# A change to a kernel

A Trainium2 kernel in Tile. Each change is traced through the code before it is run; then its result is given, and at the end why.

## The inputs

From the reference program:

~~~python
D_MODEL = 1024
BATCH = 1
SEQ = 256
DEPTH = 2
MLSTM_INNER = 2 * D_MODEL
MLSTM_HEADS = 4
MLSTM_HEAD_DIM = MLSTM_INNER // MLSTM_HEADS
MLSTM_CONV = 4
QKV_BLOCK = 4
MLSTM_CHUNK = 128
S5_GROUP = 16
S5_GROUPS = D_MODEL // S5_GROUP
S5_STATE = 64
S5_CHUNK = 128
DT_MIN = 0.001
DT_MAX = 0.1
D_FF = 2816
N_EXPERTS = 8
TOP_K = 2
N_EVEN = (DEPTH + 1) // 2
N_ODD = DEPTH // 2
DEEPNORM_ALPHA = (2 * DEPTH) ** 0.25
DEEPNORM_BETA = (8 * DEPTH) ** -0.25
LN_EPS = 1e-5
GRID_W = 64
CTX_LEN = 256
N_MIXERS = 3
EPS = 1e-6
ROPE_BASE = 10000.0
Q_BLOCK = 128
N_MOD = 6
MLA_HEADS = 8
MLA_NOPE = 128
MLA_ROPE = 64
MLA_V = 128
MLA_Q_RANK = 384
MLA_KV_RANK = 256
HG_HEADS = 8
HG_DK = D_MODEL // HG_HEADS
HG_DV = D_MODEL // HG_HEADS
HG_CHUNK = 64
DF_HEADS = 8
DF_DQK = D_MODEL // (2 * DF_HEADS)
DF_DV = 2 * DF_DQK
D_FF_2 = -(-(8 * D_MODEL) // (3 * 256)) * 256
N_MLA = (DEPTH + N_MIXERS - 1) // N_MIXERS
N_HG = (DEPTH + N_MIXERS - 2) // N_MIXERS
N_DF = DEPTH // N_MIXERS
def setup_inputs(seed=0):
    out = dict(first_inputs(seed))
    for name, value in second_inputs(seed + 1).items():
        if name != "x":
            out[name + "_2"] = value
    return out
def setup_inputs(seed=0):
    import zlib
    import numpy as np
    out = dict(_drawn_inputs(seed))
    spreads = {}
    factors = {'ada_b': 3.279,
     'ln_mix_g': 2.729,
     'ln_mix_b': 2.83,
     'ln_ffn_g': 2.924,
     'ln_ffn_b': 2.824,
     'mlstm_conv_b': 6.962,
     'mlstm_norm_w': 8.0,
     'mlstm_skip': 8.0,
     's5_lambda_re': 64.0,
     's5_lambda_im': 40.512,
     's5_b_re': 64.0,
     's5_b_im': 64.0,
     's5_c_re': 46.016,
     's5_c_im': 64.0,
     's5_log_dt': 55.424,
     's5_b_glu': 6.132,
     'norm1_w_2': 7.053,
     'norm2_w_2': 6.452,
     'mla_q_norm_w_2': 8.0,
     'mla_kv_norm_w_2': 8.0,
     'mla_qn_w_2': 8.0,
     'mla_qr_w_2': 8.0,
     'mla_kn_w_2': 8.0,
     'mla_kr_w_2': 8.0,
     'hg_o_norm_w_2': 27.082}
    for name, (base, spread) in spreads.items():
        noise = np.random.default_rng([zlib.crc32(name.encode()), seed]).standard_normal(out[name].shape)
        drawn = base * np.exp(spread * noise) if base else spread * noise
        out[name] = jnp.asarray(drawn.astype(out[name].dtype))
    for name, factor in factors.items():
        out[name] = (out[name] * factor).astype(out[name].dtype)
    return out
~~~

## The kernel

This version passes the check below. Parts that the changes do not touch are left out, as marked.

~~~python
import math
from contextlib import ExitStack
import numpy as np
import concourse.bass as bass
import concourse.tile as tile
from concourse import mybir
F32 = mybir.dt.float32
FR = mybir.dt.float32r
I32 = mybir.dt.int32
U32 = mybir.dt.uint32
AF = mybir.ActivationFunctionType
OP = mybir.AluOpType
AX = mybir.AxisListType
PSUM = bass.MemoryType.PSUM
P = 128
D = 1024
T = 256
NT = 2
KD = 8
FF = 2816
KF = 22
NE = 8
# ... lines 23 to 68 left out
    oh = np.zeros((4, 4, P), f)
    for h in range(4):
        oh[h, h] = 1.0
# ... lines 72 to 212 left out
class Ring:
    def __init__(self, K, pre, raw, half, dma):
        self.K, self.pre, self.raw, self.half, self.dma = K, pre, raw, half, dma
    def load(self, src, shape):
        K = self.K
# ... lines 218 to 220 left out
    def split(self, src, shape):
        K = self.K
        h = K.wp.tile([P] + list(shape), FR, name=self.pre + "wh", tag=self.pre + "wh", bufs=self.half)
        l = K.wp.tile([P] + list(shape), FR, name=self.pre + "wl", tag=self.pre + "wl", bufs=self.half)
        K.split(h, l, src)
        return h, l
class Kern:
    def __init__(self, tc, A, cats, ctx, dbg=None):
        self.tc, self.nc, self.A, self.cats, self.ctx = tc, tc.nc, A, cats, ctx
        self.dbg = dbg or {}
        self.E = {}
        self.cp = ctx.enter_context(tc.tile_pool(name="cp", bufs=1))
        self.wp = ctx.enter_context(tc.tile_pool(name="wp", bufs=1))
        self.xp = ctx.enter_context(tc.tile_pool(name="xp", bufs=1))
        self.rp = ctx.enter_context(tc.tile_pool(name="rp", bufs=1))
        self.dp = ctx.enter_context(tc.tile_pool(name="dp", bufs=1, space=bass.MemoryType.DRAM))
# ... lines 237 to 242 stand in the diff
        t = pool.tile([P, n], F32, name=name)
# ... lines 244 to 251 left out
    def psum(self, name="mm", bufs=None):
        return self.ps.tile([P, 512], F32, name=name, tag="mm", bufs=self.n_ps)
# ... lines 254 to 256 left out
    def split(self, h, l, src):
        self.nc.scalar.copy(h, src)
        self.nc.vector.tensor_sub(l, src, h.bitcast(F32))
# ... lines 260 to 264 left out
    def rsqrt(self, v, n, pool):
        V = self.nc.vector
        t = pool.tile([P, n], I32, name="rq_t", tag="rq_t", bufs=2)
        V.tensor_scalar(t, v.bitcast(I32), 1, None, op0=OP.logical_shift_right)
# ... lines 269 to 273 left out
        for i in range(4):
            V.tensor_tensor(a, y, y, op=OP.mult)
            V.tensor_tensor(a, a, v, op=OP.mult)
            V.tensor_scalar(a, a, -0.5, 1.5, op0=OP.mult, op1=OP.add)
# ... lines 278 to 283 stand in the diff
        for m in range(2):
# ... lines 285 to 290 stand in the diff
        k = 0
        for src, per in units:
            raw = self.ring.load(src, [per, n])
            step = max(1, 1024 // n)
            for a in range(0, per, step):
                b = min(per, a + step)
                h, l = self.ring.split(raw[:, a:b], [b - a, n])
                for kk in range(b - a):
                    for t in range(nt):
                        ts = slice(t * P, (t + 1) * P)
# ... lines 301 to 306 stand in the diff
        raw = self.ring.load(src, [per, 512])
        for a in range(0, per, 2):
            h, l = self.ring.split(raw[:, a:a + 2], [2, 512])
            for kk in range(2):
                k = a + kk
# ... lines 312 to 317 stand in the diff
            p = self.psum("tp")
# ... lines 319 to 339 left out
        return self.rp.tile([P, D], F32, name=name, tag="row", bufs=self.n_row)
    def row_load(self, vec):
        t = self.row("rowl")
        self.nc.gpsimd.dma_start(t, bass.AP(tensor=vec.tensor, offset=vec.offset, ap=[[0, P], [1, D]]))
        return t
    def ada_init(self):
        nc, CC = self.nc, self.CC
        self.cs = self.cp.tile([P, KD, 32], F32, name="cs")
        nc.vector.memset(self.cs, 0.0)
        for j, c in enumerate(("c", "c2", "cc")):
            nc.scalar.activation(self.cs[:, :, j], CC[c], AF.Silu)
# ... lines 351 to 357 stand in the diff
        for _ in range(min(n, len(self.ada_todo))):
            l, ch, hf = self.ada_todo.pop(0)
            c0, c1 = (0, 1) if l < 2 else (1, 3) if l == 2 or ch < 2 else (1, 2)
            w = c1 - c0
            n_ = 2 * ch + hf
            p = self.psum("ada")
            for kh in range(2):
                raw = self.ring.load(self.A[f"ada{l}"][n_, kh], [4, 512])
                for j in range(4):
                    nc.tensor.matmul(p[32 * j:32 * j + 32], lhsT=self.cs[:, 4 * kh + j, :], rhs=raw[:, j],
# ... lines 368 to 395 stand in the diff
    def gate(self, l, ch, i=0):
        self.ada_until(l, ch)
        return self.row_load(self.gates[l, ch][i:i + 1])
    def fold(self, l, ch, i):
        V = self.nc.vector
        sh, sc = self.mod(l, ch), self.mod(l, ch + 1)
# ... lines 402 to 408 left out
        sh, sc = self.mod(l + 2, ch, i), self.mod(l + 2, ch + 1, i)
# ... lines 410 to 415 left out
        for hf in range(2):
# ... lines 417 to 424 left out
        nc.scalar.activation(r, r, AF.Identity, bias=nb, scale=z)
# ... lines 426 to 431 left out
        return self.xp.tile([P, NT, D], F32, name=name, tag="x", bufs=2)
# ... lines 433 to 441 left out
    def mlstm(self, uh, ul, evac_out, before_out):
        nc, tc, A, C = self.nc, self.tc, self.A, self.C
        V, S, Te = nc.vector, nc.scalar, nc.tensor
        with ExitStack() as st:
            mp = st.enter_context(tc.tile_pool(name="ml", bufs=1))
            M = self.load_cat("cml", mp)
            def proj(n, h):
                w = mp.tile([P, 4, P], F32, name="W" + n)
                nc.gpsimd.tensor_tensor(
                    w.rearrange("p m (b o) -> p m b o", o=4),
                    M["w" + n][:, 4 * h:4 * h + 4, None, :].to_broadcast([P, 4, 32, 4]),
                    C["mask4"].rearrange("p (b o) -> p b o", o=4)[:, None].to_broadcast([P, 4, 32, 4]), op=OP.mult)
                return w
# ... lines 455 to 461 stand in the diff
                        M["t" + n][:, m, None, :].to_broadcast([P, 32, 4]),
                        C["mask4"].rearrange("p (b o) -> p b o", o=4), op=OP.mult)
# ... lines 464 to 471 left out
            for u in range(8):
                def ev(p, u=u):
                    nc.any.tensor_copy(xm[:, 2 * u:2 * u + 2], p)
# ... lines 475 to 481 stand in the diff
                        V.scalar_tensor_tensor(xa[:, d:], xm[:, m, :T - d], M["cw"][:, m, j:j + 1], xa[:, d:],
                                               op0=OP.mult, op1=OP.add)
                    S.activation(xc[:, m], xa, AF.Silu)
            pg = self.psum("pg")
            for i in range(32):
                j = i % 4
# ... lines 488 to 494 stand in the diff
            Te.matmul(pi[:4, T:], lhsT=C["selF"], rhs=ga, start=True, stop=True)
# ... lines 496 to 513 left out
            for t in range(NT):
                ts = slice(t * P, (t + 1) * P)
                Te.transpose(pc[:, 8 * t:8 * t + 4], a[:, ts], C["ident"][:4, :4])
                Te.transpose(pc[:, 8 * t + 4:8 * t + 8], b[:, ts], C["ident"][:4, :4])
            col = mp.tile([P, NT, 2, 4], F32, name="col")
# ... lines 519 to 528 stand in the diff
                    for g in range(2):
# ... lines 530 to 535 left out
                for t in range(NT):
                    p = self.psum("v")
                    for i in range(4):
                        m = 4 * h + i
# ... lines 540 to 558 stand in the diff
                S.activation(dm, dm, AF.Exp)
                psc = self.psum("psc")
                for i in range(4):
                    Te.matmul(psc[:, 0:T], lhsT=kT[:, i, 0:P], rhs=qT[:, i, :], start=(i == 0), stop=(i == 3))
# ... lines 563 to 568 stand in the diff
                Te.matmul(pd[:, 1:2], lhsT=dm[:, P:T], rhs=one, start=True, stop=False)
                Te.matmul(pd[:, 1:2], lhsT=dm[:, T:384], rhs=one, start=False, stop=True)
                pn = [self.psum("pn") for _ in range(NT)]
                Te.matmul(pn[0], lhsT=dm[:, 0:P], rhs=v[:, 0], start=True, stop=True)
                Te.matmul(pn[1], lhsT=dm[:, P:T], rhs=v[:, 0], start=True, stop=False)
                Te.matmul(pn[1], lhsT=dm[:, T:384], rhs=v[:, 1], start=False, stop=True)
                sc = mp.tile([P, 6, NT], F32, name="sc", bufs=2)
# ... lines 576 to 588 left out
                V.tensor_scalar(vv, vv, LN_EPS, None, op0=OP.add)
# ... lines 590 to 608 stand in the diff
                    evac_out(t, hf, acc[hf][t])
    def swiglu(self, uh, ul, w13, w2, w2t, evac_out):
        nc, tc = self.nc, self.tc
        with ExitStack() as st:
            fp = st.enter_context(tc.tile_pool(name="ff", bufs=1))
            acc = [[self.psum("acc") for _ in range(NT)] for _ in range(2)]
            def up(g):
                per = min(4, KF - 4 * g)
                hh = fp.tile([P, 4, T], FR, name="hh", bufs=2)
                hl = fp.tile([P, 4, T], FR, name="hl", bufs=2)
                for i in range(per):
                    def ev(p, i=i):
                        sg = fp.tile([P, T], F32, name="sg", bufs=3)
                        nc.scalar.activation(sg, p[:, 0], AF.Silu)
                        nc.vector.tensor_tensor(sg, sg, p[:, 1], op=OP.mult)
                        self.split(hh[:, i], hl[:, i], sg)
                    self.lin_ws(w13[4 * g + i], uh, ul, KD, ev)
                    yield hh, hl, per
            def down(g, hh, hl, per):
                for hf in range(2):
                    src = w2[hf, g] if per == 4 else w2t[hf, 0]
                    self.acc_xs(src, hh, hl, acc[hf], g == 0, per < 4, per)
# ... lines 631 to 642 left out
        V, S = nc.vector, nc.scalar
        k = cos
        V.tensor_scalar(k, ph, 1.0 / (2 * math.pi), 12582912.0, op0=OP.mult, op1=OP.add)
        V.tensor_scalar(k, k, 12582912.0, None, op0=OP.subtract)
# ... lines 647 to 650 left out
        S.activation(cos, cos, AF.Sin, bias=self.halfpi, scale=-1.0)
        S.activation(sin, ph, AF.Sin)
    def s5_prep(self, sp):
        V, S = self.nc.vector, self.nc.scalar
        K = self.K5 = self.load_cat("cs5", sp)
# ... lines 656 to 684 left out
        V.tensor_tensor(den, den, t0, op=OP.add)
# ... lines 686 to 688 left out
        V.tensor_tensor(t0, t0, t1, op=OP.add)
        V.tensor_tensor(kr, t0, den, op=OP.mult)
        V.tensor_tensor(t0, pi[:, 1], K["lr"], op=OP.mult)
        V.tensor_tensor(t1, am, K["li"], op=OP.mult)
        V.tensor_tensor(t0, t0, t1, op=OP.subtract)
        V.tensor_tensor(ki, t0, den, op=OP.mult)
# ... lines 695 to 704 left out
        V.tensor_scalar(th4, th, 4.0, None, op0=OP.mult)
# ... lines 706 to 723 left out
        nc, C, K, sp = self.nc, self.C, self.K5, self.sp
        V, S, Te = nc.vector, nc.scalar, nc.tensor
# ... lines 726 to 768 left out
        V, S, Te, Po = nc.vector, nc.scalar, nc.tensor, nc.gpsimd
# ... lines 770 to 835 left out
    def glu(self, gh, gl, evac_out):
        nc, A = self.nc, self.A
        V, S = nc.vector, nc.scalar
        bv, bg = self.row_load(A["glub"][0]), self.row_load(A["glub"][1])
        st = ExitStack()
        gp = st.enter_context(self.tc.tile_pool(name="glu", bufs=2))
        for c in range(4):
            def ev(t, p, c=c):
                f = slice(256 * c, 256 * c + 256)
                sg = gp.tile([P, 256], F32, name="glu_g")
                V.tensor_tensor(sg, p[:, 256:], bg[:, f], op=OP.add)
                S.activation(sg, sg, AF.Sigmoid)
                vl = gp.tile([P, 256], F32, name="glu_v")
                V.tensor_tensor(vl, p[:, :256], bv[:, f], op=OP.add)
                V.tensor_tensor(vl, vl, sg, op=OP.mult)
                evac_out(t, f, vl)
            self.lin_xs([(A["glu"][c, kh], 4) for kh in range(2)], gh, gl, KD, NT, ev)
        st.close()
    def moe(self, n, G, B, after_u, acc):
        nc, tc, A, C = self.nc, self.tc, self.A, self.C
        V, S, Te, Po = nc.vector, nc.scalar, nc.tensor, nc.gpsimd
        with ExitStack() as st:
            mp = st.enter_context(tc.tile_pool(name="moe", bufs=1))
            K = self.load_cat("cmoe", mp)
# ... lines 860 to 870 left out
            sel = mp.tile([P, NT, NE], F32, name="sel")
# ... lines 872 to 880 left out
                c1 = mp.tile([P, NE, NE], F32, name="c1", bufs=2)
# ... lines 882 to 916 left out
                oh = mp.tile([P, NT, 2, P], FR, name="oh", tag="oh", bufs=1)
# ... lines 918 to 924 left out
            def gather(oh, n):
                w = n * P
                xh = mp.tile([P, KD, 2 * P], FR, name="xh", tag="xh", bufs=2)
                xl = mp.tile([P, KD, 2 * P], FR, name="xl", tag="xl", bufs=2)
                for kk in range(0, KD, 2):
                    p = self.psum("gx")
                    for j in range(2):
                        k = kk + j
                        for t in range(NT):
                            for c, src in enumerate((th_, tl_)):
                                Te.matmul(p[:, j * T:j * T + w], lhsT=src[:, t, k * P:(k + 1) * P],
                                          rhs=oh[:, t, :n].rearrange("p a b -> p (a b)"),
# ... lines 937 to 994 stand in the diff
            over = nc.values_load(mxi[0:1, 0:1], min_val=0, max_val=T,
                                  skip_runtime_bounds_check_because="a count of at most 256 tokens")
            with tc.If(over > P):
# ... lines 998 to 1009 stand in the diff
        nc.scalar.dma_start(x, A["x"].rearrange("(t p) d -> p t d", p=P))
        sh, sc = self.mod(0, 0), self.mod(0, 1)
        uh, ul = self.uT()
        self.affine_T([x[:, t] for t in range(NT)], sc, sh, uh, ul)
# ... lines 1014 to 1020 left out
        uh, ul = self.uT()
# ... lines 1022 to 1025 left out
        r2 = self.xtile("r")
        s5s = ExitStack()
        sp = s5s.enter_context(self.tc.tile_pool(name="s5w", bufs=1))
# ... lines 1029 to 1048 left out
        acc = self.xtile("acc")
# ... lines 1050 to 1060 left out
        sq = pool.tile([P, 512], F32, name="sq", tag="sq", bufs=1)
# ... lines 1062 to 1077 left out
    def add_gated(self, x, gate):
        nc = self.nc
        def ev(t, hf, p):
            s = slice(hf * 512, (hf + 1) * 512)
            tmp = self.xp.tile([P, 512], F32, name="gtd", tag="ada_acc", bufs=2)
            nc.vector.tensor_tensor(tmp, p, gate[:, s], op=OP.mult)
            nc.vector.tensor_tensor(x[:, t, s], x[:, t, s], tmp, op=OP.add)
        return ev
    def rope(self, dst, src, t, nh, pool):
        V = self.nc.vector
# ... lines 1088 to 1094 stand in the diff
        tv = tmp.rearrange("p h (x f d) -> p h x f d", x=2, f=2)
        kv = K["sin"][:, t].rearrange("p (x f d) -> p x f d", x=2, f=2)
# ... lines 1097 to 1100 left out
        V.tensor_tensor(dst, dst, tmp, op=OP.add)
    def mla_project(self, uh, ul, pool, q, k, v, k0, rope):
        nc, A, C, K = self.nc, self.A, self.C, self.KA
        V, S, Te, Po = nc.vector, nc.scalar, nc.tensor, nc.gpsimd
        cqh = pool.tile([P, 3, T], FR, name="cqh", tag="cqh", bufs=1)
        cql = pool.tile([P, 3, T], FR, name="cql", tag="cql", bufs=1)
        ckh = pool.tile([P, 2, T], FR, name="ckh", tag="ckh", bufs=1)
        ckl = pool.tile([P, 2, T], FR, name="ckl", tag="ckl", bufs=1)
        pa = [self.psum("pa") for _ in range(NT)]
        pb = [self.psum("pb") for _ in range(NT)]
        for g in range(4):
            raw = self.ring.load(A["a_in"][g], [2, 704])
            for kk in range(2):
                h, l = self.ring.split(raw[:, kk], [704])
                kx = 2 * g + kk
                for t in range(NT):
# ... lines 1117 to 1136 stand in the diff
            self.split(cqh[:, :, ts], cql[:, :, ts], p[:, :384].rearrange("p (k t) -> p k t", k=3))
            p = self.psum("cT")
            for i in range(2):
                Te.transpose(p[:, i * P:(i + 1) * P], cn[:, 384 + i * P:384 + (i + 1) * P], C["ident"])
# ... lines 1141 to 1152 left out
            nc.any.tensor_copy(k[2][64:128, ks], p[64:128, :P])
        def heads(t, p, dst, off, ks, wcol):
            sq = pool.tile([P, 512], F32, name="sq", tag="sq", bufs=1)
            S.activation(sq[:, :512], p, AF.Square)
# ... lines 1157 to 1168 stand in the diff
            s8 = pool.tile([P, 8], F32, name="s8", tag="s8", bufs=2)
            V.reduce_sum(s8, sq[:, :512].rearrange("p (h d) -> p h d", h=8), axis=AX.X)
            z = self.rms(s8, 8, 64.0, pool)
            r1 = pool.tile([P, 8, 64], F32, name="r1", tag="r1", bufs=1)
            V.tensor_tensor(r1, p.rearrange("p (h d) -> p h d", h=8), z[:, :, None].to_broadcast([P, 8, 64]), op=OP.mult)
# ... lines 1174 to 1197 stand in the diff
        scale = 1.0 / math.sqrt(192.0)
        nk = n // P
        es, pts = {}, {}
        def scores(h, t):
            ts = slice(t * P, (t + 1) * P)
            p = self.psum("s")
            Te.matmul(p[:, :n], lhsT=q[0][:, h, ts], rhs=k[0][:, h, :n], start=True, stop=False)
            Te.matmul(p[:, :n], lhsT=q[1][:, h // 2, ts], rhs=k[1 + h % 2][:, :n], start=False, stop=True)
# ... lines 1206 to 1212 stand in the diff
        def turn(h, t):
            ts = slice(t * P, (t + 1) * P)
            if t == 0:
                pts[h] = pool.tile([P, 4, T], F32, name="pt", tag="pt", bufs=2)
            p = self.psum("pT")
            for j in range(nk):
                Te.transpose(p[:, j * P:(j + 1) * P], es[h, t][:, j * P:(j + 1) * P], C["ident"])
            nc.any.tensor_copy(pts[h][:, :nk, ts], p[:, :n].rearrange("p (j t) -> p j t", j=nk))
        def out(h):
            p = self.psum("o")
            for j in range(nk):
                Te.matmul(p[:, :T], lhsT=vs(j)[:, h * P:(h + 1) * P], rhs=pts[h][:, j], start=(j == 0), stop=(j == nk - 1))
            self.split(oh[:, h], ol[:, h], p[:, :T])
# ... lines 1226 to 1236 left out
        for hf in range(2):
            self.lin_xs([(w[hf, i], 4) for i in range(2)], oh, ol, KD, NT, lambda t, p, hf=hf: ev(t, hf, p))
    def mla_layer(self, x, xc):
        nc, tc, A = self.nc, self.tc, self.A
# ... lines 1241 to 1245 left out
            kn = ap.tile([P, 8, 512], F32, name="kn")
# ... lines 1247 to 1256 left out
                q = (ap.tile([P, 8, T], F32, name="qn", tag="qn", bufs=1), ap.tile([P, 4, T], F32, name="qr", tag="qr", bufs=1))
# ... lines 1258 to 1274 left out
        nc, K = self.nc, self.KH
        V, S = nc.vector, nc.scalar
# ... lines 1277 to 1280 left out
        S.activation(e, a, AF.Exp, scale=-1.0)
        S.activation(e, e, AF.Ln, bias=1.0)
        V.scalar_tensor_tensor(lnl, d, 0.0, e, op0=OP.min, op1=OP.subtract)
        V.tensor_scalar(d, d, -1.0, None, op0=OP.mult)
        V.scalar_tensor_tensor(ln1, d, 0.0, e, op0=OP.min, op1=OP.subtract)
        V.tensor_tensor(dif, ln1, lnl, op=OP.subtract)
# ... lines 1287 to 1289 left out
        V, S, Po = nc.vector, nc.scalar, nc.gpsimd
        o = 8 * dr + 4 * hg
        bc = lambda a: a[:, o:o + 4, None].to_broadcast([P, 4, T])
        e = hp.tile([P, 4, T], F32, name="ge", tag="h_Qt", bufs=2)
        S.activation(e, z, AF.Abs)
        S.activation(e, e, AF.Exp, scale=-1.0)
        S.activation(e, e, AF.Ln, bias=1.0)
        V.scalar_tensor_tensor(e, z, 0.0, e, op0=OP.min, op1=OP.subtract)
        V.tensor_tensor(z, e, z, op=OP.subtract)
        Po.tensor_tensor(z, z, bc(self.ln1), op=OP.add)
        S.activation(k, z, AF.Exp)
        V.tensor_tensor(e, e, bc(self.ldif), op=OP.add)
        S.activation(z, e, AF.Abs)
        S.activation(z, z, AF.Exp, scale=-1.0)
        S.activation(z, z, AF.Ln, bias=1.0)
        V.scalar_tensor_tensor(lf, e, 0.0, z, op0=OP.max, op1=OP.add)
        Po.tensor_tensor(lf, lf, bc(self.lnl), op=OP.add)
    def hg_in(self, part, hg, uh, ul, dst, func=None):
        nc = self.nc
        for u in range(2):
            def ev(p, u=u):
                o = dst[:, 2 * u:2 * u + 2]
                if func is None:
                    nc.any.tensor_copy(o, p)
                else:
                    nc.scalar.activation(o, p, func)
            self.lin_ws(self.A["h_in"][part, 2 * hg + u], uh, ul, KD, ev)
    def hg_ctx(self, uh, ul, Sf, Sb, hp):
        nc, C, A = self.nc, self.C, self.A
        V, S, Te, Po = nc.vector, nc.scalar, nc.tensor, nc.gpsimd
        K = self.load_cat("chc", hp)
# ... lines 1321 to 1352 left out
        nc, C, K, A = self.nc, self.C, self.KH, self.A
        V, S, Te, Po = nc.vector, nc.scalar, nc.tensor, nc.gpsimd
        acc = [[self.psum("acc") for _ in range(NT)] for _ in range(2)]
# ... lines 1356 to 1441 left out
                ho = hp.tile([P, 4, P], F32, name="ho", tag="hho", bufs=1)
# ... lines 1443 to 1446 left out
        for hf in range(2):
# ... lines 1448 to 1450 left out
        nc, tc, A = self.nc, self.tc, self.A
# ... lines 1452 to 1472 left out
        uh, ul = self.uT()
# ... lines 1474 to 1476 left out
        nc, A = self.nc, self.A
# ... lines 1478 to 1483 left out
def build(tc, A, cats, out, dbg=None, only2=False):
    with ExitStack() as ctx:
        K = Kern(tc, A, cats, ctx, dbg)
        K.n_row = 4
        K.CC = K.load_cat("ccd", K.cp)
# ... lines 1489 to 1502 left out
    A = {n: nc.dram_tensor(n, a.shape, F32, kind="ExternalInput").ap() for n, a in arrays.items()}
# ... lines 1504 to 1508 left out
~~~

## The check

Each version is built for the chip and then run in the instruction-level simulator with its race detector on. The run must end, and the outputs must be finite and agree with the reference within bounds. A version can fail by a data race, a semaphore race, a deadlock, NaN or inf, wrong values, a read of memory that it has not written, or a refusal by the build. The simulator fills memory that was never written with NaN and refuses most reads of bytes that still belong to an earlier tile. Tile gives a tile its slot at its first write; tiles of one tag take their slots in the order in which the code first writes them, while other ready work may be reordered; a deadlock over slots is found when the kernel is built.

## Change 1, to the kernel above

~~~diff
--- before.py
+++ after.py
@@ -237,6 +237,7 @@
         self.ps = ctx.enter_context(tc.tile_pool(name="ps", bufs=1, space=PSUM))
         self.ring = Ring(self, "", 3, 3, self.nc.sync)
         self.n_ps = 8
+        self.now, self.later, self.ticking = 0, [], False
         self.C = self.load_cat("cst", self.cp)
     def load_cat(self, name, pool, dma=None):
         n = self.A[name].shape[1]
@@ -278,6 +279,22 @@
             V.tensor_tensor(z, y, a, op=OP.mult)
             y = z
         return z
+    def defer(self, fn, d=1):
+        self.later.append((self.now + d, fn))
+    def tick(self):
+        self.now += 1
+        if self.ticking:
+            return
+        self.ticking = True
+        while True:
+            due = sorted((w, i) for i, (w, _) in enumerate(self.later) if w <= self.now)
+            if not due:
+                break
+            self.later.pop(due[0][1])[1]()
+        self.ticking = False
+    def flush(self):
+        while self.later:
+            self.tick()
     def lin_ws(self, unit, Xh, Xl, kt, evac):
         raw = self.ring.load(unit, [2, kt, P])
         p = self.psum()
@@ -285,6 +302,7 @@
             h, l = self.ring.split(raw[:, m], [kt, P])
             for k in range(kt):
                 self.mm3(p[:, m * T:(m + 1) * T], h[:, k], l[:, k], Xh[:, k], Xl[:, k], k == 0, k == kt - 1)
+        self.tick()
         evac(p.rearrange("p (m t) -> p m t", m=2))
     def lin_xs(self, units, Xh, Xl, kt, nt, evac, n=512):
         ps = [self.psum() for _ in range(nt)]
@@ -301,6 +319,7 @@
                         self.mm3(ps[t][:, :n], Xh[:, k, ts], Xl[:, k, ts], h[:, kk], l[:, kk], k == 0, k == kt - 1)
                     k += 1
         assert k == kt
+        self.tick()
         for t in range(nt):
             evac(t, ps[t])
     def acc_xs(self, src, Xh, Xl, ps, first, last, per=4):
@@ -312,6 +331,7 @@
                 for t, p in enumerate(ps):
                     ts = slice(t * P, (t + 1) * P)
                     self.mm3(p, Xh[:, k, ts], Xl[:, k, ts], h[:, kk], l[:, kk], first and k == 0, last and k == per - 1)
+        self.tick()
     def affine_T(self, srcs, G, B, dh, dl=None):
         nc = self.nc
         for kk in range(0, KD, 2):
@@ -351,7 +371,7 @@
         self.ab = CC["b"].rearrange("p (l c k) -> p l c k", l=4, c=6)
         for ch in (1, 4):
             nc.vector.tensor_scalar(self.ab[:, :, ch], self.ab[:, :, ch], 1.0, None, op0=OP.add)
-        self.mods, self.gates = {}, {}
+        self.mods, self.gates, self.ada_fin = {}, {}, []
         self.ada_todo = [(l, ch, hf) for l in range(4) for ch in range(6) for hf in range(2)]
     def ada_pump(self, n):
         nc = self.nc
@@ -368,28 +388,40 @@
                                      start=(kh == 0), stop=(kh == 1), tile_position=(0, 32 * j))
             acc = self.xp.tile([P, 512], F32, name="ada_acc", tag="ada_acc", bufs=2)
             nc.any.tensor_copy(acc, p)
-            q = self.psum("adb")
-            if ch % 3 < 2:
-                if hf == 0:
-                    self.mods[l, ch] = self.cp.tile([P, KD, w], F32, name=f"mod{l}{ch}")
-                for k in range(4):
-                    nc.tensor.matmul(q[:, k * w:(k + 1) * w], lhsT=acc[:, k * P:(k + 1) * P], rhs=self.C["sel"][:, c0:c1],
-                                     start=True, stop=True)
-                ks = slice(4 * hf, 4 * hf + 4)
-                nc.vector.tensor_tensor(self.mods[l, ch][:, ks], q[:, :4 * w].rearrange("p (k w) -> p k w", k=4),
-                                        self.ab[:, l, ch, ks, None].to_broadcast([P, 4, w]), op=OP.add)
-            else:
-                if hf == 0:
-                    self.gates[l, ch] = self.dp.tile([w, D], F32, name=f"gate{l}{ch}")
-                nc.tensor.matmul(q[:w], lhsT=self.C["sel"][:, c0:c1], rhs=acc, start=True, stop=True)
-                b = self.A["adab"][l:l + 1, n_ * 512:(n_ + 1) * 512]
-                bt = self.xp.tile([2, 512], F32, name="ada_bt", tag="ada_bt", bufs=2)
-                nc.gpsimd.dma_start(bt[:w], bass.AP(tensor=b.tensor, offset=b.offset, ap=[[0, w], [1, 512]]))
-                nc.vector.scalar_tensor_tensor(bt[:w], q[:w], 1.0 if l < 2 else 0.0, bt[:w], op0=OP.add, op1=OP.add)
-                nc.gpsimd.dma_start(self.gates[l, ch][:, hf * 512:(hf + 1) * 512], bt[:w])
+            if len(self.ada_fin) == 2:
+                self.ada_finish()
+            self.ada_fin.append((l, ch, hf, c0, w, acc))
+            self.defer(self.ada_finish)
+    def ada_finish(self):
+        nc = self.nc
+        if not self.ada_fin:
+            return
+        l, ch, hf, c0, w, acc = self.ada_fin.pop(0)
+        q = self.psum("adb")
+        sel = self.C["sel"][:, c0:c0 + w]
+        if ch % 3 < 2:
+            if hf == 0:
+                self.mods[l, ch] = self.cp.tile([P, KD, w], F32, name=f"mod{l}{ch}")
+            for k in range(4):
+                nc.tensor.matmul(q[:, k * w:(k + 1) * w], lhsT=acc[:, k * P:(k + 1) * P], rhs=sel, start=True, stop=True)
+            ks = slice(4 * hf, 4 * hf + 4)
+            nc.vector.tensor_tensor(self.mods[l, ch][:, ks], q[:, :4 * w].rearrange("p (k w) -> p k w", k=4),
+                                    self.ab[:, l, ch, ks, None].to_broadcast([P, 4, w]), op=OP.add)
+            return
+        if hf == 0:
+            self.gates[l, ch] = self.dp.tile([w, D], F32, name=f"gate{l}{ch}")
+        nc.tensor.matmul(q[:w], lhsT=sel, rhs=acc, start=True, stop=True)
+        n = 2 * ch + hf
+        b = self.A["adab"][l:l + 1, n * 512:(n + 1) * 512]
+        bt = self.xp.tile([2, 512], F32, name="ada_bt", tag="ada_bt", bufs=2)
+        nc.gpsimd.dma_start(bt[:w], bass.AP(tensor=b.tensor, offset=b.offset, ap=[[0, w], [1, 512]]))
+        nc.vector.scalar_tensor_tensor(bt[:w], q[:w], 1.0 if l < 2 else 0.0, bt[:w], op0=OP.add, op1=OP.add)
+        nc.gpsimd.dma_start(self.gates[l, ch][:, hf * 512:(hf + 1) * 512], bt[:w])
     def ada_until(self, l, ch):
         while self.ada_todo and self.ada_todo[0] <= (l, ch, 1):
             self.ada_pump(1)
+        while self.ada_fin and self.ada_fin[0][:2] <= (l, ch):
+            self.ada_finish()
     def mod(self, l, ch, i=0):
         self.ada_until(l, ch)
         return self.mods[l, ch][:, :, i]
@@ -455,7 +487,7 @@
             G = mp.tile([P, 32, 32], F32, name="G")
             V.memset(G, 0.0)
             for m in range(16):
-                td = mp.tile([P, 3, P], F32, name="td", bufs=1)
+                td = mp.tile([P, 3, P], F32, name="td", tag="hn", bufs=2)
                 for j, n in enumerate("qkv"):
                     nc.gpsimd.tensor_tensor(
                         td[:, j].rearrange("p (b o) -> p b o", o=4),
@@ -475,7 +507,7 @@
                 self.lin_ws(A["w_in"][u], uh, ul, KD, ev)
                 self.ada_pump(1)
                 for m in (2 * u, 2 * u + 1):
-                    xa = mp.tile([P, T], F32, name="xa", bufs=2)
+                    xa = mp.tile([P, T], F32, name="xa", tag="dm", bufs=2)
                     S.activation(xa, xm[:, m], AF.Identity, bias=M["cb"][:, m:m + 1], scale=M["cw"][:, m, 3:4])
                     for j in range(3):
                         d = 3 - j
@@ -488,7 +520,7 @@
                 src = xc[:, i] if i < 16 else xm[:, i - 16]
                 Te.matmul(pg[32 * j:32 * j + 32, :T], lhsT=G[:, i], rhs=src, start=(i < 4), stop=(i >= 28),
                           tile_position=(0, 32 * j))
-            ga = mp.tile([P, T], F32, name="ga")
+            ga = mp.tile([P, T], F32, name="ga", tag="ho", bufs=1)
             V.tensor_copy(ga, pg[:, :T])
             pi = self.psum("pi")
             Te.matmul(pi[:4, :T], lhsT=C["selI"], rhs=ga, start=True, stop=True)
@@ -519,10 +551,16 @@
             V.tensor_copy(col, pc[:, :16])
             self.dump("ml_col", col)
             acc = [[self.psum("acc") for _ in range(NT)] for _ in range(2)]
-            for h in range(4):
+            st_ = {}
+            def z_unit(h, u):
+                if u == 0:
+                    st_["nz", h] = mp.tile([P, 4, T], F32, name="nz", bufs=2)
+                nz = st_["nz", h]
+                def ev(p):
+                    S.activation(nz[:, 2 * u:2 * u + 2], p, AF.Silu)
+                self.lin_ws(A["w_in"][8 + 2 * h + u], uh, ul, KD, ev)
+            def qkv(h):
                 W = {n: proj(n, h) for n in "qkv"}
-                hTh = mp.tile([P, 4, T], FR, name="hTh")
-                hTl = mp.tile([P, 4, T], FR, name="hTl")
                 qT = mp.tile([P, 4, T], F32, name="qT", bufs=1)
                 kT = mp.tile([P, 4, T], F32, name="kT", bufs=1)
                 for n, dst in (("q", qT), ("k", kT)):
@@ -540,19 +578,17 @@
                         Te.matmul(p[:, i * P:(i + 1) * P], lhsT=xm[:, m, t * P:(t + 1) * P], rhs=W["v"][:, i],
                                   start=True, stop=True)
                     nc.any.tensor_copy(v[:, t], p)
-                nz = mp.tile([P, 4, T], F32, name="nz", bufs=1)
-                for u in range(2):
-                    def ev(p, u=u):
-                        S.activation(nz[:, 2 * u:2 * u + 2], p, AF.Silu)
-                    self.lin_ws(A["w_in"][8 + 2 * h + u], uh, ul, KD, ev)
-                    self.ada_pump(1)
+                nz = st_["nz", h]
                 for i in range(4):
                     m = 4 * h + i
                     V.scalar_tensor_tensor(xc[:, m], xc[:, m], M["sk"][:, m:m + 1], nz[:, i], op0=OP.mult, op1=OP.mult)
                     V.tensor_scalar(nz[:, i], nz[:, i], M["nw"][:, m:m + 1], None, op0=OP.mult)
+                st_["qkv", h] = qT, kT, v
+            def scores(h):
+                qT, kT, v = st_["qkv", h]
                 pm = self.psum("pm")
                 Te.matmul(pm[:, :T], lhsT=C["oneh"][:, h], rhs=mx, start=True, stop=True)
-                dm = mp.tile([P, 384], F32, name="dm", bufs=2)
+                dm = st_["dm", h] = mp.tile([P, 384], F32, name="dm", tag="dm", bufs=2)
                 V.scalar_tensor_tensor(dm[:, 0:P], pm[:, 0:P], col[:, 0, 0, h:h + 1], C["cap"], op0=OP.add, op1=OP.min)
                 V.tensor_scalar(dm[:, P:T], pm[:, P:T], col[:, 0, 0, h:h + 1], None, op0=OP.add)
                 V.scalar_tensor_tensor(dm[:, T:], pm[:, P:T], col[:, 1, 0, h:h + 1], C["cap"], op0=OP.add, op1=OP.min)
@@ -563,6 +599,8 @@
                 for i in range(4):
                     Te.matmul(psc[:, T:384], lhsT=kT[:, i, P:T], rhs=qT[:, i, P:T], start=(i == 0), stop=(i == 3))
                 V.scalar_tensor_tensor(dm, psc[:, :384], 512.0 ** -0.5, dm, op0=OP.mult, op1=OP.mult)
+            def values(h):
+                dm, v = st_["dm", h], st_["qkv", h][2]
                 pd = self.psum("pd")
                 one = C["ones"][:, 0:1]
                 Te.matmul(pd[:, 0:1], lhsT=dm[:, 0:P], rhs=one, start=True, stop=True)
@@ -590,19 +628,46 @@
                 z = self.rsqrt(vv, NT, mp)
                 V.tensor_tensor(r, r, z, op=OP.mult)
                 V.scalar_tensor_tensor(mu, mu, -1.0, r, op0=OP.mult, op1=OP.mult)
+                hns = st_["hn", h] = []
+                for t in range(NT):
+                    hn = mp.tile([P, 512], F32, name="hn", tag="hn", bufs=2)
+                    S.activation(hn, pn[t], AF.Identity, bias=mu[:, t:t + 1], scale=r[:, t:t + 1])
+                    hns.append(hn)
+            def turned(h):
+                hTh = mp.tile([P, 4, T], FR, name="hTh")
+                hTl = mp.tile([P, 4, T], FR, name="hTl")
+                nz = st_["nz", h]
                 for t in range(NT):
                     ts = slice(t * P, (t + 1) * P)
-                    hn = mp.tile([P, 512], F32, name="hn", bufs=1)
-                    S.activation(hn, pn[t], AF.Identity, bias=mu[:, t:t + 1], scale=r[:, t:t + 1])
                     p = self.psum("hT")
                     for i in range(4):
-                        Te.transpose(p[:, i * P:(i + 1) * P], hn[:, i * P:(i + 1) * P], C["ident"])
-                    ho = mp.tile([P, 4, P], F32, name="ho", bufs=1)
+                        Te.transpose(p[:, i * P:(i + 1) * P], st_["hn", h][t][:, i * P:(i + 1) * P], C["ident"])
+                    ho = mp.tile([P, 4, P], F32, name="ho", tag="ho", bufs=1)
                     V.tensor_tensor(ho, p.rearrange("p (k t) -> p k t", k=4), nz[:, :, ts], op=OP.mult)
                     V.tensor_tensor(ho, ho, xc[:, 4 * h:4 * h + 4, ts], op=OP.add)
                     self.split(hTh[:, :, ts], hTl[:, :, ts], ho)
+                st_["hT", h] = hTh, hTl
+            def out(h):
                 for hf in range(2):
-                    self.acc_xs(A["w_out"][hf, h], hTh, hTl, acc[hf], h == 0, h == 3)
+                    self.acc_xs(A["w_out"][hf, h], *st_["hT", h], acc[hf], h == 0, h == 3)
+            for h in range(5):
+                if h < 4:
+                    z_unit(h, 0)
+                if h:
+                    values(h - 1)
+                if h < 4:
+                    z_unit(h, 1)
+                    qkv(h)
+                    self.ada_pump(1)
+                else:
+                    self.ada_pump(2)
+                if h:
+                    turned(h - 1)
+                if h < 4:
+                    scores(h)
+                self.ada_pump(1)
+                if h:
+                    out(h - 1)
             before_out()
             for hf in range(2):
                 for t in range(NT):
@@ -937,58 +1002,64 @@
                                           start=(t == 0 and c == 0), stop=(t == 1 and c == 1))
                     self.affine_split(p, kk, G, B, xh, xl, w)
                 return xh, xl
-            def expert(e, oh, j, xh, xl):
+            def routes(e, oh, j):
                 o32 = oh[:, :, j].bitcast(F32)
                 p = self.psum("ge")
                 for t in range(NT):
                     Te.matmul(p[:, 0:NE], lhsT=o32[:, t], rhs=gt[:, t], start=(t == 0), stop=(t == 1))
-                ge = mp.tile([P, NE], F32, name="ge", tag="ge", bufs=2)
+                for t in range(NT):
+                    Te.transpose(p[:, (1 + t) * P:(2 + t) * P], o32[:, t], C["ident"])
+                ge = mp.tile([P, NE], F32, name="ge", tag="ge", bufs=4)
                 V.tensor_copy(ge, p[:, :NE])
-                p = self.psum("ot")
-                for t in range(NT):
-                    Te.transpose(p[:, t * P:(t + 1) * P], o32[:, t], C["ident"])
-                ot = mp.tile([P, NT, P], FR, name="ot", tag="ot", bufs=2)
-                nc.any.tensor_copy(ot, p[:, :T])
-                s = slice(j * P, (j + 1) * P)
-                ys = [self.psum("ys") for _ in range(2)]
-                def up(g):
-                    per = min(4, KF - 4 * g)
-                    hh = mp.tile([P, 4, P], FR, name="mhh", tag="mhh", bufs=2)
-                    hl = mp.tile([P, 4, P], FR, name="mhl", tag="mhl", bufs=2)
-                    for c in range(per // 2):
-                        def ev(t, p, c=c):
-                            sg = mp.tile([P, 256], F32, name="msg", tag="msg", bufs=2)
-                            S.activation(sg, p[:, :256], AF.Silu)
-                            V.tensor_tensor(sg, sg, p[:, 256:], op=OP.mult)
+                ot = mp.tile([P, NT, P], FR, name="ot", tag="ot", bufs=4)
+                nc.any.tensor_copy(ot, p[:, P:3 * P])
+                return ge[:, e:e + 1], ot
+            def output(ys, ge, ot):
+                yh, yl = (mp.tile([P, 2, 512], FR, name=n_, tag=n_, bufs=1) for n_ in ("yh", "yl"))
+                for hf in range(2):
+                    S.activation(yh[:, hf], ys[hf], AF.Copy, scale=ge)
+                    V.scalar_tensor_tensor(yl[:, hf], ys[hf], ge, yh[:, hf].bitcast(F32), op0=OP.mult, op1=OP.subtract)
+                def back():
+                    for hf in range(2):
+                        f = slice(512 * hf, 512 * hf + 512)
+                        for t in range(NT):
+                            q = self.psum("sc")
+                            Te.matmul(q, lhsT=ot[:, t], rhs=yh[:, hf], start=True, stop=False)
+                            Te.matmul(q, lhsT=ot[:, t], rhs=yl[:, hf], start=False, stop=True)
+                            V.tensor_tensor(acc[:, t, f], acc[:, t, f], q, op=OP.add)
+                self.defer(back)
+            def expert(e, xh, xl, route, ahead):
+                ge, ot = route
+                ys = []
+                def down(g, hh, hl, per):
+                    if g == 0:
+                        ys.extend(self.psum("ys") for _ in range(2))
+                    for hf in range(2):
+                        src = A["m2"][e, hf, g] if per == 4 else A["m2t"][e, hf, 0]
+                        self.acc_xs(src, hh, hl, ys[hf:hf + 1], g == 0, per < 4, per)
+                    if per < 4:
+                        output(ys, ge, ot)
+                for c in range(11):
+                    g, i = c // 2, c % 2
+                    if i == 0:
+                        hh = mp.tile([P, 4, P], FR, name="mhh", tag="mhh", bufs=3)
+                        hl = mp.tile([P, 4, P], FR, name="mhl", tag="mhl", bufs=3)
+                    def ev(t, p, i=i, hh=hh, hl=hl):
+                        sg = mp.tile([P, 256], F32, name="msg", tag="msg", bufs=2)
+                        S.activation(sg, p[:, :256], AF.Silu)
+                        V.tensor_tensor(sg, sg, p[:, 256:], op=OP.mult)
+                        def turn():
                             q = self.psum("mT")
                             for a in range(2):
                                 Te.transpose(q[:, a * P:(a + 1) * P], sg[:, a * P:(a + 1) * P], C["ident"])
-                            self.split(hh[:, 2 * c:2 * c + 2], hl[:, 2 * c:2 * c + 2], q[:, :T].rearrange("p (a b) -> p a b", a=2))
-                        self.lin_xs([(A["m13"][e, 2 * g + c, kh], 4) for kh in range(2)], xh[:, :, s], xl[:, :, s], KD, 1, ev)
-                        yield hh, hl, per
-                def down(g, hh, hl, per):
-                    for hf in range(2):
-                        src = A["m2"][e, hf, g] if per == 4 else A["m2t"][e, hf, 0]
-                        self.acc_xs(src, hh, hl, ys[hf:hf + 1], g == 0, per < 4, per)
-                last = None
-                for g in range(6):
-                    for i, now in enumerate(up(g)):
-                        if i == 0 and last:
-                            down(*last)
-                    last = (g,) + now
-                down(*last)
-                for hf in range(2):
-                    f = slice(512 * hf, 512 * hf + 512)
-                    yg = mp.tile([P, 512], F32, name="yg", tag="yg", bufs=1)
-                    S.activation(yg, ys[hf], AF.Copy, scale=ge[:, e:e + 1])
-                    yh = mp.tile([P, 512], FR, name="yh", tag="yh", bufs=1)
-                    yl = mp.tile([P, 512], FR, name="yl", tag="yl", bufs=1)
-                    self.split(yh, yl, yg)
-                    for t in range(NT):
-                        q = self.psum("sc")
-                        Te.matmul(q, lhsT=ot[:, t], rhs=yh, start=True, stop=False)
-                        Te.matmul(q, lhsT=ot[:, t], rhs=yl, start=False, stop=True)
-                        V.tensor_tensor(acc[:, t, f], acc[:, t, f], q, op=OP.add)
+                            self.split(hh[:, 2 * i:2 * i + 2], hl[:, 2 * i:2 * i + 2],
+                                       q[:, :T].rearrange("p (a b) -> p a b", a=2))
+                        self.defer(turn)
+                    self.lin_xs([(A["m13"][e, c, kh], 4) for kh in range(2)], xh, xl, KD, 1, ev)
+                    if i == 1 or c == 10:
+                        self.defer(lambda g=g, hh=hh, hl=hl, per=2 + 2 * i: down(g, hh, hl, per), 2)
+                    if c in ahead:
+                        ahead[c]()
             V.memset(acc, 0.0)
             pos1 = mp.tile([P, NT, NE], F32, name="pos1")
             V.tensor_scalar(pos1, pos[:, :NT], -128.0, None, op0=OP.add)
@@ -998,12 +1069,20 @@
                 for e in range(NE):
                     oh = places(1, e, 1)
                     xh, xl = gather(oh, 1)
-                    expert(e, oh, 0, xh, xl)
-            for e in range(0, NE, 2):
+                    expert(e, xh[:, :, :P], xl[:, :, :P], routes(e, oh, 0), {})
+                    self.flush()
+            pair, route = {}, {}
+            def prepare(e):
                 oh = places(0, e, 2)
-                xh, xl = gather(oh, 2)
+                pair[e] = gather(oh, 2)
                 for j in range(2):
-                    expert(e + j, oh, j, xh, xl)
+                    route[e + j] = routes(e + j, oh, j)
+            prepare(0)
+            for e in range(NE):
+                s = slice(e % 2 * P, e % 2 * P + P)
+                xh, xl = (a[:, :, s] for a in pair[e - e % 2])
+                expert(e, xh, xl, route[e], {3: lambda: prepare(e + 1)} if e % 2 and e + 1 < NE else {})
+            self.flush()
     def block1(self):
         nc, A = self.nc, self.A
         x = self.xtile("x0")
@@ -1088,7 +1167,7 @@
         K = self.KA
         def tab(a):
             return K[a][:, t, None, :].to_broadcast([P, nh, 64])
-        tmp = pool.tile([P, 8, 64], F32, name="rp", tag="rp", bufs=1)
+        tmp = pool.tile([P, 8, 64], F32, name="rp", tag="sq", bufs=1)
         tmp = tmp[:, :nh]
         V.tensor_tensor(dst, src, tab("cos"), op=OP.mult)
         sv = src.rearrange("p h (x f d) -> p h x f d", x=2, f=2)
@@ -1117,20 +1196,25 @@
                     ts = slice(t * P, (t + 1) * P)
                     self.mm3(pa[t][:, :384], uh[:, kx, ts], ul[:, kx, ts], h[:, :384], l[:, :384], kx == 0, kx == 7)
                     self.mm3(pb[t][:, :320], uh[:, kx, ts], ul[:, kx, ts], h[:, 384:], l[:, 384:], kx == 0, kx == 7)
+        self.ada_pump(1)
+        cns = []
         for t in range(NT):
-            ts = slice(t * P, (t + 1) * P)
             ss = pool.tile([P, 3], F32, name="ss3", tag="ss3", bufs=2)
             parts = ((pa[t][:, :384], 384, 0), (pb[t][:, :256], 256, 384), (pb[t][:, 256:320], 64, 704))
             for i, (src, n, _) in enumerate(parts):
                 self.sumsq(src, n, pool, ss[:, i:i + 1])
                 V.tensor_scalar(ss[:, i:i + 1], ss[:, i:i + 1], 1.0 / n, None, op0=OP.mult)
             z = self.rms(ss, 3, 1.0, pool)
-            cn = pool.tile([P, 704], F32, name="cn", tag="cn", bufs=1)
+            cn = pool.tile([P, 704], F32, name="cn", tag="cn", bufs=2)
             off = 0
             for i, (src, n, ro) in enumerate(parts):
                 V.scalar_tensor_tensor(cn[:, off:off + n], src, z[:, i:i + 1], K["row"][:, ro:ro + n] if i < 2 else
                                        K["row"][:, 704:768], op0=OP.mult, op1=OP.mult)
                 off += n
+            cns.append(cn)
+        self.ada_pump(1)
+        for t, cn in enumerate(cns):
+            ts = slice(t * P, (t + 1) * P)
             p = self.psum("cT")
             for i in range(3):
                 Te.transpose(p[:, i * P:(i + 1) * P], cn[:, i * P:(i + 1) * P], C["ident"])
@@ -1157,12 +1241,14 @@
             s4 = pool.tile([P, 4], F32, name="s4", tag="s4", bufs=2)
             V.reduce_sum(s4, sq[:, :512].rearrange("p (h d) -> p h d", h=4), axis=AX.X)
             z = self.rms(s4, 4, float(P), pool)
-            hn = pool.tile([P, 4, P], F32, name="hn4", tag="pe", bufs=2)
+            hn = pool.tile([P, 4, P], F32, name="hn4", tag="pe", bufs=3)
             V.tensor_tensor(hn, p.rearrange("p (h d) -> p h d", h=4), z[:, :, None].to_broadcast([P, 4, P]), op=OP.mult)
-            q_ = self.psum("hT")
-            for i in range(4):
-                Te.transpose(q_[:, i * P:(i + 1) * P], hn[:, i], C["ident"])
-            S.activation(dst[:, off:off + 4, ks], q_.rearrange("p (h t) -> p h t", h=4), AF.Copy, scale=wcol)
+            def turn():
+                q_ = self.psum("hT")
+                for i in range(4):
+                    Te.transpose(q_[:, i * P:(i + 1) * P], hn[:, i], C["ident"])
+                S.activation(dst[:, off:off + 4, ks], q_.rearrange("p (h t) -> p h t", h=4), AF.Copy, scale=wcol)
+            self.defer(turn)
         def ropes(t, p):
             sq = pool.tile([P, 512], F32, name="sq", tag="sq", bufs=1)
             S.activation(sq[:, :512], p, AF.Square)
@@ -1174,24 +1260,34 @@
             Po.tensor_tensor(r1, r1, K["row"][:, None, 640:704].to_broadcast([P, 8, 64]), op=OP.mult)
             r2 = r1
             if rope:
-                r2 = pool.tile([P, 8, 64], F32, name="r2", tag="r2", bufs=1)
+                r2 = pool.tile([P, 8, 64], F32, name="r2", tag="r2", bufs=2)
                 self.rope(r2, r1, t, 8, pool)
-            q_ = self.psum("rT")
-            for i in range(4):
-                Te.transpose(q_[:, i * P:(i + 1) * P], r2[:, 2 * i:2 * i + 2].rearrange("p h d -> p (h d)"), C["ident"])
-            nc.any.tensor_copy(q[1][:, :, t * P:(t + 1) * P], q_.rearrange("p (h t) -> p h t", h=4))
-        for c in range(4):
+            def turn():
+                q_ = self.psum("rT")
+                for i in range(4):
+                    Te.transpose(q_[:, i * P:(i + 1) * P], r2[:, 2 * i:2 * i + 2].rearrange("p h d -> p (h d)"), C["ident"])
+                nc.any.tensor_copy(q[1][:, :, t * P:(t + 1) * P], q_.rearrange("p (h t) -> p h t", h=4))
+            self.defer(turn)
+        def uq(c):
             if c < 2:
-                ev = lambda t, p, c=c: heads(t, p, k[0], 4 * c, slice(k0 + t * P, k0 + (t + 1) * P), K["kn"])
-            else:
-                ev = lambda t, p, c=c: nc.any.tensor_copy(v[:, t, 512 * (c - 2):512 * (c - 1)], p)
-            self.lin_xs([(A["a_ukv"][c], 2)], ckh, ckl, 2, NT, ev)
-        for c in range(3):
-            if c < 2:
-                ev = lambda t, p, c=c: heads(t, p, q[0], 4 * c, slice(t * P, (t + 1) * P), K["qn"])
+                ev = lambda t, p: heads(t, p, q[0], 4 * c, slice(t * P, (t + 1) * P), K["qn"])
             else:
                 ev = ropes
             self.lin_xs([(A["a_uq"][c], 3)], cqh, cql, 3, NT, ev)
+        def ukv(c):
+            if c < 2:
+                ev = lambda t, p: heads(t, p, k[0], 4 * c, slice(k0 + t * P, k0 + (t + 1) * P), K["kn"])
+            else:
+                ev = lambda t, p: nc.any.tensor_copy(v[:, t, 512 * (c - 2):512 * (c - 1)], p)
+            self.lin_xs([(A["a_ukv"][c], 2)], ckh, ckl, 2, NT, ev)
+        uq(2)
+        ukv(0)
+        uq(0)
+        ukv(1)
+        uq(1)
+        ukv(2)
+        ukv(3)
+        self.flush()
     def attend(self, q, k, vs, n, pool, oh, ol):
         nc, C = self.nc, self.C
         V, S, Te, Po = nc.vector, nc.scalar, nc.tensor, nc.gpsimd
@@ -1206,7 +1302,7 @@
             st = pool.tile([P, 4], F32, name="smx", tag="smx", bufs=4)
             V.reduce_max(st[:, 0:1], p[:, :n], axis=AX.X)
             V.tensor_scalar(st[:, 1:2], st[:, 0:1], -scale, None, op0=OP.mult)
-            e = es[h, t] = pool.tile([P, 512], F32, name="pe", tag="pe", bufs=2)
+            e = es[h, t] = pool.tile([P, 512], F32, name="pe", tag="pe", bufs=3)
             S.activation(e[:, :n], p[:, :n], AF.Exp, bias=st[:, 1:2], scale=scale, accum_out=st[:, 2:3])
             V.reciprocal(st[:, 3:4], st[:, 2:3])
             V.tensor_scalar(e[:, :n], e[:, :n], st[:, 3:4], None, op0=OP.mult)
~~~

### Trace

1. Hunks in order.
- `Kern.__init__`: `now`, `later`, `ticking`.
- New `defer`, `tick`, `flush`. `lin_ws`, `lin_xs` and `acc_xs` now tick.
- `ada_pump` is split. `ada_fin` holds at most two `acc` tiles (tag `ada_acc`, bufs=2), and `ada_until` drains it.
- mLSTM tags: `td` joins `hn` (2), `xa` joins `dm` (2), `ga` joins `ho` (1).
- mLSTM head loop becomes a five-trip pipeline. `nz` gets 2 slots, `hn` gets 2.
- MoE: `routes` uses one PSUM bank, `ge` and `ot` get 4 slots, `mhh` and `mhl` get 3, `yh` and `yl` become [P,2,512]. `turn`, `down` and `back` are deferred, and `prepare` runs ahead.
- MLA: `rp` moves to tag `sq`, `cn` gets 2, `pe` 3, `r2` 2. The transposes are deferred and the projections reordered.

2. Does `tick` re-enter badly? A nested tick adds 1 to `now` and returns on `if self.ticking`. The outer `while True` recomputes `due` and pops the smallest (w, i), so equal times run in insertion order. `flush` ticks until `later` is empty. Nothing is lost.

3. MoE by hand. Let `now` be n after the tick of c=1.
- Its evac defers turn(1) at n+1 and down(0) at n+2.
- The c=2 tick runs turn(1), and turn(2) gets n+2.
- The c=3 tick runs down(0), inserted earlier. Its two `acc_xs` raise `now` to n+4, then turn(2) runs. down(0) reads columns written by turn(0) and turn(1), both issued.
- c=5: down(1) is at n+6. turn(2) and turn(3) have run, and turn(4) follows it.
- Tail: the c=9 evac at m-1 gives down(4) m+1. The c=10 evac at m gives turn(10) m+1 and down(5) m+2.
- The next expert's c=0 tick runs down(4), turn(10), then down(5) with `per=2 + 2 * 0`, which selects `m2t` and `last`. `output` follows, and `back` runs at that expert's c=1 tick.
No consumer is issued before its producer.

4. MoE slots.
- `msg`: turn(c-1) runs in the tick before c's evac, so one or two are live.
- `mhh`: groups 4 and 5 are live at the tail, and the next expert's group 0 is first written in turn(0) after both downs. Three slots suffice.
- `yh` and `yl`: `back` precedes the next `output`.
- `ot`: at e=1, c=3, route 0's `back` has already run at c=1. Routes 1, 2 and 3 are live, below 4.
- `xh`: the current pair plus the prepared one make 2.
- `oh` has one slot, with all its readers inside `gather` and `routes`.

5. Closures: `ev` binds i, hh and hl as defaults, and the down lambda binds g, hh, hl and per. `lambda: prepare(e + 1)` is called inside the same trip, so e is right. e=7 gives `{}`.

6. Operands. `routes` puts `ge` in columns 0..7 and the transposes in 128..383 of one bank. The `ge` group is stopped first. By the Trainium skill's PSUM page, clearing has_written leaves the data alone, so the finished `ge` survives. In `output`, `scalar_tensor_tensor` has one PSUM tensor (`ys[hf]`); the scalar and `yh` are in SBUF. ScalarE and VectorE read `ys` in one bank, but VectorE needs `yh` first, which orders them. yl = ys·ge − yh is the former residue.

7. mLSTM.
- z_unit(0,0), z_unit(0,1), qkv(0), scores(0). Then h=1: z_unit(1,0) writes `nz`(1) in slot 1 while `nz`(0) is kept for `turned(0)`.
- values(0) reads `v` and `dm`(0) before qkv(1) rewrites `v`.
- scores(1) takes the second `dm` slot.
- `hTh` is written in turned(0) and read in out(0), before turned(1).
- h=4: values(3), turned(3), out(3), with last at h==3.
- `xc` is scaled only for head h, and turned(h) follows it.
- PSUM: four `acc` are first written in out(0). Later pd, two pn and one projection make 8, and `hn` now frees the pn banks inside `values`. No held bank needs a later one.
- `ga` in the `ho` slot has its selector matmuls far before the first `ho`; `td` and `xa` likewise end before their tags' next users.

8. `ada_acc` has two slots. At h=4 `ada_pump(2)` leaves two in `ada_fin`. The following `ada_pump(1)` executes `nc.any.tensor_copy(acc, p)` before `if len(self.ada_fin) == 2: self.ada_finish()`. Is that a slot cycle? The third copy waits for the first acc's release. That release needs only the `adb` matmuls, whose operands are ready, and a PSUM slot behind p. Live banks are 4 acc, p and q: 6 of 8. Nothing in that finish depends on the third copy, so ready work may be issued first. No cycle.

9. `gtd` shares `ada_acc`. The first `acc_xs` tick in out(3) empties `ada_fin`, so the mLSTM leaves no acc held for a later `gtd`.

10. `ada_until` pops `ada_fin[0][:2] <= (l, ch)` in FIFO order, so both halves of `mods` and `gates` exist before return. A stale deferred call returns on `if not self.ada_fin`.

11. Could an `ada_finish` pending at `tc.If(over > P)` be emitted inside the branch? Then `mods` would stay unwritten when the branch is skipped. `glu` ends with four ticks, and `ada_until` finishes what it pumps up to its target. A pump inside the left-out routing lines would expose this; those lines and `after_u` are not printed. The branch's own `flush` empties its expert work.

12. MLA.
- Each projection but `ukv(2)` and `ukv(3)` defers two turns, run at the next tick before new evacs. `pe` needs 2 of 3, `r2` 2 of 2.
- Without rope, `r2 = r1` with bufs=1: ropes(1) waits for turn(0), issued after ukv(0)'s matmuls. These need banks: 2 (uq) + 2 (ukv) + 1 = 5 of 8, and no operand comes from r1(1). It delays, without a cycle.
- `rope`'s tmp in `sq`: the square has been reduced into `s8` before.
- `cn` has 2 slots for two t. `flush()` ends the function.

13. Space. mLSTM: +4096 (nz) +2048 (hn) −2048 (xa) −1024 (ga) −1536 (td) = +1536 B. MoE: +2 KiB ot, +4 KiB mhh/mhl, +2 KiB y, about 8 KiB. MLA: +2816 +2048 +2048 −2048 = 4864 B. Totals cannot be formed from the printed lines.

14. Weighing: no certain fault appears. What stays open is the MoE branch catching a pending `ada_finish`, SBUF room, and the tight tags `ada_acc` and `r1`. The riskiest new access is the third `ada_acc` copy, closed by the independent `adb` matmuls with banks free. The forecast is that it passes.

Verdict before the run: it passes the check (chance of passing: 66 in 100).

### Result

The version passed the check.

## Why change 1 passed

A near version read memory that it had not written, or went out of bounds:

~~~text
RuntimeError: Attempt to read data for sbuf tensor mhh_15157 (id: 2681) accessed memory that's potentially conflicting with
  - mhh_14701 (line 1040, 
~~~

From that version to this one:

~~~diff
--- before.py
+++ after.py
@@ -238,5 +238,5 @@
         self.ring = Ring(self, "", 3, 3, self.nc.sync)
         self.n_ps = 8
-        self.now, self.later = 0, []
+        self.now, self.later, self.ticking = 0, [], False
         self.C = self.load_cat("cst", self.cp)
     def load_cat(self, name, pool, dma=None):
@@ -284,8 +284,13 @@
     def tick(self):
         self.now += 1
-        due = [f for w, f in self.later if w <= self.now]
-        self.later = [(w, f) for w, f in self.later if w > self.now]
-        for f in due:
-            f()
+        if self.ticking:
+            return
+        self.ticking = True
+        while True:
+            due = sorted((w, i) for i, (w, _) in enumerate(self.later) if w <= self.now)
+            if not due:
+                break
+            self.later.pop(due[0][1])[1]()
+        self.ticking = False
     def flush(self):
         while self.later:
~~~

The easiest place to break is the last group of each expert. Let c=10's tick be m. `turn` for c=10 is deferred to m+1. `down(4)` is also at m+1 and was inserted earlier. `down(5)` is at m+2. The next tick starts `down(4)`, whose first `acc_xs` ticks again, to m+2.

In the near version the due list was a snapshot: `due = [f for w, f in self.later if w <= self.now]`. It already held `turn`, still waiting behind `down(4)`. The nested tick then ran `down(5)` inside `down(4)`, so group 5's `mhh` was read before its first write by `self.split(hh[:, 2 * i:2 * i + 2], ...)`. The tile's bytes still belonged to an earlier one. The message fits: a read of `mhh_15157` meets `mhh_14701`. That this pair is group 5 and the slot's former owner is likely; the message does not give the group.

Here `if self.ticking: return` makes the nested tick only count. The outer loop then picks the smallest (w, i) again: `turn` at m+1, then `down(5)` at m+2. The scheduling rule comes from the code. That reading bytes of an earlier tile is refused comes from the check and the message.

On a chip. No chip run of this version is shown, and a pass in the simulator leaves that open.

The trace in hindsight. Step 3 decided it, with step 2: its tail order `down(4), turn(10), then down(5)` recounts correctly to m+1, m+1, m+2; the near version's snapshot with an unguarded nested tick breaks it, and the guard with the re-sort keeps it.

Step 14 misplaces the risk: "The riskiest new access is the third `ada_acc` copy". The near run failed on `mhh`, at the nested tick that steps 2 and 3 treat.

The space sums in step 13 recount: 1536 B, about 8 KiB and 4864 B. The pass settles that the build finds room and no slot cycle at `ada_acc` or `r1`. It also shows that no pending `ada_finish` in the `tc.If` branch did harm in this run; whether the branch was taken is not shown. Steps 11 and 13 rested on left-out lines.

To carry over. When work is deferred through a tick and a deferred function can itself tick, run the queue by hand at the last, short group: check that a nested tick cannot start a consumer while its producer waits in an outer snapshot.
